# A change to a kernel

A Trainium2 kernel in Tile. Each change is traced through the code before it is run; then its result is given, and at the end why.

## The inputs

From the reference program:

~~~python
D_MODEL = 1024
BATCH = 1
SEQ = 1024
DEPTH = 2
HEAD_DIM = 64
SB_HEADS = 8
SB_WIDTH = SB_HEADS * HEAD_DIM
NSA_HEADS = 8
NSA_KV_HEADS = 2
NSA_GROUP = NSA_HEADS // NSA_KV_HEADS
NSA_WIDTH = NSA_HEADS * HEAD_DIM
NSA_KV_WIDTH = NSA_KV_HEADS * HEAD_DIM
CMP_LEN = 32
CMP_STRIDE = 16
CMP_HIDDEN = 128
SLC_BLOCK = 64
SLC_TOPK = 8
WINDOW = 256
Q_BLOCK = 128
ROPE_THETA = 10000.0
EPS = 1e-6
NEG = -1e30
FORCE = 1e4
IN_SIZES = (SB_WIDTH, SB_WIDTH, SB_WIDTH, SB_WIDTH,
            NSA_WIDTH, NSA_KV_WIDTH, NSA_KV_WIDTH, NSA_KV_WIDTH, NSA_KV_WIDTH, NSA_KV_WIDTH, NSA_KV_WIDTH,
            NSA_WIDTH, 3 * NSA_HEADS, D_MODEL, D_MODEL)
N_IN = sum(IN_SIZES)
kernel_name = "hybrid_stickbreaking_nsa_adaln"
_drawn_inputs = setup_inputs
def setup_inputs(seed: int = 0) -> dict:
    key = jax.random.key(seed)
    ks = jax.random.split(key, 24)
    L, D, d = DEPTH, D_MODEL, HEAD_DIM
    nrm = lambda k, shape, s: jax.random.normal(k, shape, jnp.float32) * s
    return {
        "x": nrm(ks[0], (BATCH, SEQ, D), 1.0),
        "c": nrm(ks[1], (BATCH, D), 1.0),
        "ada_w": nrm(ks[2], (L, D, 3 * D), 0.5 * D ** -0.5),
        "ada_b": nrm(ks[3], (L, 3 * D), 0.01),
        "norm_g": 1.0 + nrm(ks[4], (L, D), 0.02),
        "w_in": nrm(ks[5], (L, D, N_IN), D ** -0.5),
        "q_norm_g": 1.0 + nrm(ks[6], (L, d), 0.02),
        "kc_norm_g": 1.0 + nrm(ks[7], (L, d), 0.02),
        "ks_norm_g": 1.0 + nrm(ks[8], (L, d), 0.02),
        "kw_norm_g": 1.0 + nrm(ks[9], (L, d), 0.02),
        "cmp_pe_k": nrm(ks[10], (L, CMP_LEN, d), 0.1),
        "cmp_w1_k": nrm(ks[11], (L, CMP_LEN * d, CMP_HIDDEN), (CMP_LEN * d) ** -0.5),
        "cmp_w2_k": nrm(ks[12], (L, CMP_HIDDEN, d), CMP_HIDDEN ** -0.5),
        "cmp_pe_v": nrm(ks[13], (L, CMP_LEN, d), 0.1),
        "cmp_w1_v": nrm(ks[14], (L, CMP_LEN * d, CMP_HIDDEN), (CMP_LEN * d) ** -0.5),
        "cmp_w2_v": nrm(ks[15], (L, CMP_HIDDEN, d), CMP_HIDDEN ** -0.5),
        "w_proj_a": nrm(ks[16], (L, SB_WIDTH, D), SB_WIDTH ** -0.5),
        "w_proj_b": nrm(ks[17], (L, NSA_WIDTH, D), NSA_WIDTH ** -0.5),
        "w_out": nrm(ks[18], (L, D, D), D ** -0.5),
    }
def setup_inputs(seed=0):
    import zlib
    import numpy as np
    out = dict(_drawn_inputs(seed))
    spreads = {}
    factors = {'ada_b': 8.0,
     'norm_g': 8.0,
     'q_norm_g': 8.0,
     'kc_norm_g': 8.0,
     'ks_norm_g': 8.0,
     'kw_norm_g': 8.0,
     'cmp_pe_k': 8.0,
     'cmp_w1_k': 5.159,
     'cmp_w2_k': 4.986,
     'cmp_pe_v': 8.0}
    for name, (base, spread) in spreads.items():
        noise = np.random.default_rng([zlib.crc32(name.encode()), seed]).standard_normal(out[name].shape)
        drawn = base * np.exp(spread * noise) if base else spread * noise
        out[name] = __import__('jax').numpy.asarray(drawn.astype(out[name].dtype))
    for name, factor in factors.items():
        out[name] = (out[name] * factor).astype(out[name].dtype)
    return out
~~~

## The kernel

This version passes the check below. Parts that the changes do not touch are left out, as marked.

~~~python
import numpy as np
import concourse.bass as bass
from concourse import mybir
F32 = mybir.dt.float32
F32R = mybir.dt.float32r
BF16 = mybir.dt.bfloat16
I32 = mybir.dt.int32
AF = mybir.ActivationFunctionType
ALU = mybir.AluOpType
AX = mybir.AxisListType
PSUM = bass.MemoryType.PSUM
DRAM = bass.MemoryType.DRAM
P = 128
S = 1024
D = 1024
KD = D // P
NT = S // P
HD = 64
NEG = -1e30
EPS = 1e-6
N_IN = 5912
SBQ, SBK, SBV, SBZ = 0, 512, 1024, 1536
NQ, KC, VC, KS, VS, KW, VW = 2048, 2560, 2688, 2816, 2944, 3072, 3200
NZ, NG, MA, MB = 3328, 3840, 3864, 4888
CONST_COLS = {}
def make_consts():
    parts = []
    def put(name, a):
        a = np.asarray(a, np.float32).reshape(P, -1)
        start = sum(x.shape[1] for x in parts)
        CONST_COLS[name] = (start, start + a.shape[1])
        parts.append(a)
# ... lines 33 to 52 left out
    half = HD // 2
    freq = (10000.0 ** (-np.arange(half, dtype=np.float64) / half)).astype(np.float32)
    def table(pos):
        ang = (pos.astype(np.float32)[..., None] * freq).astype(np.float32).astype(np.float64)
        return np.cos(ang).astype(np.float32), np.sin(ang).astype(np.float32)
# ... lines 58 to 65 left out
CONSTS = make_consts()
NCONST = CONSTS.shape[1]
class Trunk:
    def __init__(self, tc, I, O, depth=2, dbg=None):
        self.tc, self.nc, self.I, self.O, self.depth = tc, tc.nc, I, O, depth
        self.dbg = dbg or {}
        self.n = 0
        self.fill = []
        self.debt = 0.0
        self.clock, self.seq, self.later = 0.0, 0, []
        self.plan, self.at, self.loaded = [], 0, {}
        self.tail = 0.1
        self.nsa_ratio = 1.05
        self.sb_ratio = 1.5
    def tl(self, pool, shape, dt, tag, **k):
        self.n += 1
        return pool.tile(list(shape), dt, tag=tag, name=f"{tag}_{self.n}", **k)
    def cst(self, name):
        a, b = CONST_COLS[name]
        return self.consts[:, a - P:b - P]
    def load_consts(self):
        nc = self.nc
        nc.sync.dma_start(self.consts, self.I["consts"][:, P:])
        nc.vector.tensor_copy(self.identb, self.ident)
        nc.vector.tensor_copy(self.mask["m_strict"], self.cst("m_strict"))
        nc.vector.tensor_copy(self.mask["m_causal"], self.cst("b_win")[:, 256:384])
    def split(self, src, hi, lo):
        nc = self.nc
        nc.scalar.copy(hi, src)
        nc.vector.tensor_tensor(lo, src, hi.bitcast(F32), ALU.subtract)
# ... lines 96 to 129 left out
    def split_raw(self, raw):
        n = raw.shape[2]
        w = self.tl(self.wpool, [P, 2, 2, 280], F32R, "w", bufs=6)
        self.split(raw, w[:, 0, :, :n], w[:, 1, :, :n])
        return w
    def load_group(self, srcs, ncols):
        return [self.split_raw(raw) for raw in self.load_raw(srcs, ncols)]
    def mm3_gen(self, ps, pairs, cost):
        nc = self.nc
        n = len(pairs)
        for x, ((lh, ll), (rh, rl)) in enumerate(pairs):
            nc.tensor.matmul(ps, lh, rh, start=(x == 0), stop=False)
            yield cost
            nc.tensor.matmul(ps, lh, rl, start=False, stop=False)
            yield cost
            nc.tensor.matmul(ps, ll, rh, start=False, stop=(x == n - 1))
            yield cost
    def t_pairs(self, w, u, half, act, ks=range(KD)):
        hi, lo = act[half]
        return [((w[k // 2][:, 0, k % 2, u * P:u * P + P], w[k // 2][:, 1, k % 2, u * P:u * P + P]),
                 (hi[:, k, :], lo[:, k, :])) for k in ks]
    def n_pairs(self, w, t, act, ncols):
        hi, lo = act[t // 4]
        sl = slice(t % 4 * P, t % 4 * P + P)
        return [((hi[:, k, sl], lo[:, k, sl]),
                 (w[k // 2][:, 0, k % 2, :ncols], w[k // 2][:, 1, k % 2, :ncols])) for k in range(KD)]
    def t_unit(self, w, u, half, act, ks=range(KD)):
        ps = self.tl(self.pproj, [P, 512], F32, "proj", bufs=2)
        self.run_gen(self.mm3_gen(ps, self.t_pairs(w, u, half, act, ks), 0.213))
        return ps
    def n_unit(self, w, t, act, ncols):
        ps = self.tl(self.pproj, [P, 512], F32, "proj", bufs=2)[:, :ncols]
        self.run_gen(self.mm3_gen(ps, self.n_pairs(w, t, act, ncols), 0.000417 * ncols))
        return ps
    def tick(self, us):
        self.clock += us
        while self.later and self.later[0][0] <= self.clock:
            self.later.pop(0)[2]()
    def defer(self, us, f):
        self.seq += 1
        self.later.append((self.clock + us, self.seq, f))
        self.later.sort(key=lambda x: x[:2])
    def flush(self):
        while self.later:
            self.clock = max(self.clock, self.later[0][0])
            self.later.pop(0)[2]()
    def run_gen(self, gen):
        for c in gen:
            self.tick(c)
    def prefetch(self, n=1):
        for x in range(self.at, self.at + n):
            if x < len(self.plan) and x not in self.loaded:
                self.loaded[x] = self.plan[x]()
    def take(self, ahead=1):
        self.prefetch(1 + ahead)
        self.at += 1
        return self.loaded.pop(self.at - 1)
    def pump(self, us):
        self.debt += us
        while self.debt > 0 and self.fill:
            try:
                c = next(self.fill[0][1])
                self.debt -= c
                self.tick(c)
            except StopIteration:
                self.fill.pop(0)
        if not self.fill:
            self.debt = 0.0
    def drain_fill(self, kind=None):
        while any(kind in (None, k) for k, _ in self.fill):
            self.run_gen(self.fill.pop(0)[1])
        self.debt = 0.0
    def run_jobs(self, jobs, ratio):
        for n in range(len(jobs) + 1):
            B = jobs[n - 1][1] if n else []
            A = jobs[n][0] if n < len(jobs) else []
            us = (jobs[n - 1][2] if n else 2.0) * ratio
            merged = []
            for x in range(max(len(A), len(B))):
                merged += A[x:x + 1] + B[x:x + 1]
            for f in merged:
                f()
                self.pump(us * (1 - self.tail) / len(merged))
            self.pump(us * self.tail)
    def run(self):
        tc, nc, I = self.tc, self.nc, self.I
        with tc.tile_pool(name="const", bufs=1) as cp, \
                tc.tile_pool(name="big", bufs=1) as self.big, \
                tc.tile_pool(name="wpool", bufs=1) as self.wpool, \
                tc.tile_pool(name="stage", bufs=2) as self.stage, \
                tc.tile_pool(name="lay", bufs=1) as self.lay, \
                tc.tile_pool(name="dram", bufs=1, space=DRAM) as self.dram, \
                tc.tile_pool(name="pproj", bufs=1, space=PSUM) as self.pproj, \
                tc.tile_pool(name="psc", bufs=1, space=PSUM) as self.psc, \
                tc.tile_pool(name="ptr", bufs=1, space=PSUM) as self.ptr, \
                tc.tile_pool(name="pav", bufs=1, space=PSUM) as self.pav:
            self.consts = self.tl(cp, [P, NCONST - P], F32, "consts")
            self.ident = self.tl(cp, [P, P], F32, "ident")
            nc.sync.dma_start(self.ident, I["consts"][:, 0:P])
            self.ones = self.tl(cp, [P, P], F32, "ones")
            nc.vector.memset(self.ones, 1.0)
# ... lines 231 to 242 left out
    def silu_c(self, pool):
        nc = self.nc
        c = self.tl(pool, [P, KD], F32, "c")
        nc.sync.dma_start(c, self.I["c"].rearrange("o (k p) -> p (o k)", p=P))
        sg = self.tl(pool, [P, KD], F32, "csg")
        nc.scalar.activation(sg, c, AF.Sigmoid)
        nc.vector.tensor_tensor(sg, sg, c, ALU.mult)
        return sg
    def mod_part(self, pool, l, part, sc, tag, steps):
        nc = self.nc
        acc = self.tl(pool, [P, D], F32, tag, bufs=1)
        def step(k):
            a = self.tl(pool, [P, D], F32, "ada", bufs=2)
            nc.sync.dma_start(a, self.I["ada_w"][l, k * P:(k + 1) * P, part * D:(part + 1) * D])
            if k == 0:
                nc.vector.tensor_scalar(acc, a, sc[:, 0:1], None, ALU.mult)
            else:
                nc.vector.scalar_tensor_tensor(acc, a, sc[:, k:k + 1], acc, ALU.mult, ALU.add)
# ... lines 261 to 263 left out
    def mod_cols(self, acc, pool=None, tag="proj", bufs=2, k0=0, k1=KD):
        ps = self.tl(pool or self.pproj, [P, 512], F32, tag, bufs=bufs)
        for k in range(k0, k1):
            self.nc.tensor.matmul(ps[:, k:k + 1], acc[:, k * P:(k + 1) * P], self.ones[:, 0:1], start=True, stop=True)
        return ps[:, 0:KD]
    def mod_ab(self, l, pool, steps):
        nc, I = self.nc, self.I
        sc = self.silu_c(pool)
        B = self.tl(self.lay, [P, KD], F32, "Bcol", bufs=2)
        A = self.tl(self.lay, [P, KD], F32, "Acol", bufs=2)
        ab = self.tl(pool, [P, 2, KD], F32, "adab")
        gn = self.tl(pool, [P, KD], F32, "gn")
        nc.sync.dma_start(ab, I["ada_b"][l, 0:2 * D].rearrange("(s k p) -> p s k", p=P, s=2))
        nc.sync.dma_start(gn, I["norm_g"][l].rearrange("(k p) -> p k", p=P))
        self.mods[l] = (A, B)
        def fin(part, ps):
            if part == 1:
                nc.vector.scalar_tensor_tensor(A, ps, 1.0, ab[:, 1], ALU.add, ALU.add)
                nc.vector.tensor_tensor(A, A, gn, ALU.mult)
            else:
                nc.vector.tensor_tensor(B, ps, ab[:, 0], ALU.add)
        acc = [self.mod_part(pool, l, part, sc, f"acc{part}", steps) for part in (1, 0)]
        def cols():
            for part, x in zip((1, 0), acc):
                fin(part, self.mod_cols(x))
        return cols
    def mod_gate(self, l, pool, steps):
        nc, I = self.nc, self.I
        sc = self.silu_c(pool)
        gate = self.tl(self.lay, [P, D], F32, "gate")
        nc.sync.dma_start(gate, I["ada_b"][l, 2 * D:3 * D].partition_broadcast(P))
        acc = self.mod_part(pool, l, 2, sc, "acc2", steps)
        def rows():
            for h in range(2):
                ps = self.tl(self.pproj, [P, 512], F32, "proj", bufs=2)
                nc.tensor.matmul(ps, self.ones, acc[:, h * 512:(h + 1) * 512], start=True, stop=True)
                nc.vector.tensor_tensor(gate[:, h * 512:(h + 1) * 512], ps, gate[:, h * 512:(h + 1) * 512], ALU.add)
        return gate, rows
    def act_half(self, half):
        return (self.tl(self.big, [P, KD, 512], F32R, f"acthi{half}"),
                self.tl(self.big, [P, KD, 512], F32R, f"actlo{half}"))
    def norm_rows(self, pool, xs, tag, on_pool=False):
        nc = self.nc
        n = len(xs)
        ss = self.tl(pool, [P, n], F32, tag + "ss")
        for t, x in enumerate(xs):
            junk = self.tl(pool, [P, D], BF16, "junk")
            nc.scalar.activation(junk, x, AF.Square, accum_out=ss[:, t:t + 1])
        r = self.rsqrt(pool, ss, n, 1.0 / D, tag, on_pool)
        for t, x in enumerate(xs):
            nc.vector.tensor_scalar(x, x, r[:, t:t + 1], None, ALU.mult)
    def norm_t(self, xs, k):
        ps = self.tl(self.ptr, [P, 512], F32, "tr", bufs=2)
        for t in range(4):
            self.nc.tensor.transpose(ps[:, t * P:(t + 1) * P], xs[t][:, k * P:(k + 1) * P], self.ident)
        return ps
    def modulate(self, pool, src, a, b, hi, lo, bufs=2, on_scalar=False):
        nc = self.nc
        h = self.tl(pool, [P, 512], F32, "h32", bufs=bufs)
        if on_scalar:
            nc.scalar.activation(h, src, AF.Identity, scale=a, bias=b)
            nc.scalar.copy(hi, h)
        else:
            nc.vector.tensor_scalar(h, src, a, b, ALU.mult, ALU.add)
            nc.scalar.activation(hi, src, AF.Identity, scale=a, bias=b)
        return lambda: nc.vector.tensor_tensor(lo, h, hi.bitcast(F32), ALU.subtract)
    def norm_first(self):
        tc, nc, I = self.tc, self.nc, self.I
        rope = self.open_rope(0)
        with tc.tile_pool(name="norm0", bufs=1, reuse_waits="tile") as pool:
            A = self.tl(self.lay, [P, KD], F32, "Acol", bufs=2)
            B = self.tl(self.lay, [P, KD], F32, "Bcol", bufs=2)
            ab = self.tl(pool, [P, 2, KD], F32, "adab")
            gn = self.tl(pool, [P, KD], F32, "gn")
            ada = {}
            acc = [self.tl(pool, [P, D], F32, f"acc{part}") for part in range(2)]
            def load_x(half):
                xs = []
                for t in range(4):
                    x = self.tl(pool, [P, D], F32, "x", bufs=4)
                    nc.sync.dma_start(x, I["x"][(half * 4 + t) * P:(half * 4 + t + 1) * P, :])
                    xs.append(x)
                return xs
            def load_ada(part):
                for k in range(KD):
                    a = self.tl(pool, [P, D], F32, "ada", bufs=4)
                    nc.sync.dma_start(a, I["ada_w"][0, k * P:(k + 1) * P, part * D:part * D + D])
                    ada[part, k] = a
            def add(part, k0, k1):
                for k in range(k0, k1):
                    if k == 0:
                        nc.vector.tensor_scalar(acc[part], ada[part, k], sc[:, 0:1], None, ALU.mult)
                    else:
                        nc.vector.scalar_tensor_tensor(acc[part], ada[part, k], sc[:, k:k + 1], acc[part],
                                                       ALU.mult, ALU.add)
            def square(half, t, on_scalar=True):
                junk = self.tl(pool, [P, D], BF16, "junk")
                s = ss[half][:, t:t + 1]
                if on_scalar:
                    nc.scalar.activation(junk, xs[half][t], AF.Square, accum_out=s)
                else:
                    nc.vector.tensor_tensor_reduce(junk, xs[half][t], xs[half][t], 1.0, 0.0, ALU.mult, ALU.add, s)
            def mm(half, k):
                hi, lo = act[half]
                for u in range(2):
                    for x, (l, r) in enumerate(((0, hi), (0, lo), (1, hi))):
                        nc.tensor.matmul(ps[half][u], w[k // 2][:, l, k % 2, u * P:u * P + P], r[:, k],
                                         start=(k == 0 and x == 0), stop=(k == KD - 1 and x == 2))
            def chunks(half, src, between):
                hi, lo = act[half]
# ... lines 374 to 384 left out
            sc = self.silu_c(pool)
            nc.sync.dma_start(ab, I["ada_b"][0, 0:2 * D].rearrange("(s k p) -> p s k", p=P, s=2))
            nc.sync.dma_start(gn, I["norm_g"][0].rearrange("(k p) -> p k", p=P))
            xs = [load_x(0)]
            ss = [self.tl(pool, [P, 4], F32, f"ss{h}") for h in range(2)]
# ... lines 390 to 404 left out
            nc.vector.scalar_tensor_tensor(A, p1, 1.0, ab[:, 1], ALU.add, ALU.add)
            nc.vector.tensor_tensor(A, A, gn, ALU.mult)
            raws = list(self.plan.pop(0)())
            load_ada(0)
            add(0, 0, KD)
            w = [self.split_raw(x) for x in raws[:2]]
            for h in range(0, KD, 4):
                pb = self.mod_cols(acc[0], self.pav if h else self.psc, "av" if h else "sc", 1 if h else 3, h, h + 4)
                nc.vector.tensor_tensor(B[:, h:h + 4], pb[:, h:h + 4], ab[:, 0, h:h + 4], ALU.add)
            w += [self.split_raw(x) for x in raws[2:]]
            xs.append(load_x(1))
            nr = {}
            def newton():
                nr[1] = self.rsqrt(pool, ss[1], 4, 1.0 / D, "nr1")
            def scale(t):
                if t % 2:
                    nc.scalar.mul(xs[1][t], xs[1][t], nr[1][:, t:t + 1])
                else:
                    nc.vector.tensor_scalar(xs[1][t], xs[1][t], nr[1][:, t:t + 1], None, ALU.mult)
            chunks(0, lambda k: raw0[:, k], {
                0: [lambda: square(1, 0)], 1: [lambda: square(1, 1, False)], 2: [lambda: square(1, 2)],
                3: [lambda: square(1, 3, False), newton], 6: [lambda: scale(0), lambda: scale(1)],
                7: [lambda: scale(2), lambda: scale(3)]})
            chunks(1, lambda k: self.norm_t(xs[1], k), {})
            self.load_consts()
            rope()
        self.mods[0] = (A, B)
        self.first = ps
        return act
    def norm_half(self, l, pool, x4, half):
        nc = self.nc
        A, B = self.mods[l]
        xs = [x4[:, t] for t in range(4)]
        self.norm_rows(pool, xs, "nr")
        hi, lo = self.act_half(half)
        def chunk(k):
            self.modulate(pool, self.norm_t(xs, k), A[:, k:k + 1], B[:, k:k + 1], hi[:, k], lo[:, k])()
        for k in range(KD):
            self.defer(6.0 + 1.0 * k, lambda k=k: chunk(k))
        return hi, lo
    def rope_table(self, pool, l, names, cos, sin, nt, tag):
        nc = self.nc
        kinds = len(names)
        g = self.tl(pool, [P, kinds, HD], F32, tag + "g")
        for x, (nm, scale) in enumerate(names):
            nc.sync.dma_start(g[:, x], self.I[nm][l].partition_broadcast(P))
            if scale != 1.0:
                nc.gpsimd.tensor_scalar(g[:, x], g[:, x], scale, None, ALU.mult)
        rt = self.tl(pool, [P, 2, nt, kinds, HD], F32, tag + "t")
        cos = cos.rearrange("p (t d) -> p t d", d=32)
        sin = sin.rearrange("p (t d) -> p t d", d=32)
        gn = self.tl(pool, [P, 2, HD], F32, "gn")[:, :kinds]
        nc.gpsimd.tensor_scalar(gn, g, -1.0, None, ALU.mult)
        for x in range(kinds):
            g1 = g[:, x:x + 1, 0:32].to_broadcast([P, nt, 32])
            g2 = g[:, x:x + 1, 32:64].to_broadcast([P, nt, 32])
            n2 = gn[:, x:x + 1, 32:64].to_broadcast([P, nt, 32])
            nc.gpsimd.tensor_tensor(rt[:, 0, :, x, 0:32], cos, g1, ALU.mult)
            nc.gpsimd.tensor_tensor(rt[:, 0, :, x, 32:64], cos, g2, ALU.mult)
            nc.gpsimd.tensor_tensor(rt[:, 1, :, x, 0:32], sin, n2, ALU.mult)
            nc.gpsimd.tensor_tensor(rt[:, 1, :, x, 32:64], sin, g1, ALU.mult)
        return rt
    def open_rope(self, l):
        self.rope_pool = self.tc.tile_pool(name=f"rope{l}", bufs=1, reuse_waits="tile")
        pool = self.rope_pool.__enter__()
        def tables():
            rk = self.rope_table(pool, l, (("ks_norm_g", 1.0), ("kw_norm_g", 1.0)),
                                 self.cst("cos"), self.cst("sin"), NT, "rk")
            rq = self.rope_table(pool, l, (("q_norm_g", HD ** -0.5),), self.cst("cos"), self.cst("sin"), NT, "rq")
            rc = self.rope_table(pool, l, (("kc_norm_g", 1.0),), self.cst("cos_c"), self.cst("sin_c"), 1, "rc")
            self.rope = (rk, rq, rc)
        return tables
    def rope_raw(self, pool, ps, rt, t, kinds, ss, tag, bufs):
        nc = self.nc
        nh = ps.shape[1] // HD
        per = nh // kinds
        x = self.tl(pool, [P, nh, HD], F32, tag + "x", bufs=2)
        nc.scalar.copy(x, ps.rearrange("p (h d) -> p h d", d=HD))
        t1 = self.tl(pool, [P, nh, HD], F32, tag + "t1", bufs=2)
        nc.scalar.activation(t1, x, AF.Square)
        nc.vector.tensor_reduce(ss, t1, AX.X, ALU.add)
        t2 = self.tl(pool, [P, nh, HD], F32, tag + "t2", bufs=bufs)
        for kd in range(kinds):
            h = slice(kd * per, (kd + 1) * per)
            A = rt[:, 0, t, kd:kd + 1].to_broadcast([P, per, HD])
            nc.vector.tensor_tensor(t2[:, h], x[:, h], A, ALU.mult)
            for o in range(2):
                B = rt[:, 1, t, kd:kd + 1, o * 32:o * 32 + 32].to_broadcast([P, per, 32])
                nc.vector.tensor_tensor(t1[:, h, o * 32:o * 32 + 32], x[:, h, 32 - o * 32:64 - o * 32], B, ALU.mult)
        nc.vector.tensor_tensor(t2, t2, t1, ALU.add)
        return t2
    def pair(self):
        return self.tl(self.stage, [P, 2, 512], F32R, "s2")
    def compress_in(self, ps, half, xs):
        st = self.pair().rearrange("p l (r m) -> p l r m", r=2)
        self.split(ps.rearrange("p (m r) -> p r m", r=2), st[:, 0], st[:, 1])
        for g in range(2):
            for r in range(2):
                self.nc.gpsimd.dma_start(xs[r * 64:r * 64 + 64, :, g, half * 256:half * 256 + 256],
                                         st[g * 64:g * 64 + 64, :, r, :].bitcast(F32))
    def w1_group(self, l, kv):
        nc = self.nc
        w1 = self.I["cmp_w1_" + kv][l].rearrange("(j p) h -> p j h", p=P)
        ws = []
        for a in range(4):
            raw = self.tl(self.wpool, [P, 2, 280], F32, "raw", bufs=4)
            rv = raw[:, :, 0:256].rearrange("p k (a b) -> p k a b", b=P)
            for kk in range(2):
                nc.sync.dma_start(rv[:, kk], w1[:, a * 4 + kk * 2:a * 4 + kk * 2 + 2, :])
            w = self.tl(self.wpool, [P, 2, 2, 280], F32R, "w", bufs=6)
            self.split(raw[:, :, :256], w[:, 0, :, :256], w[:, 1, :, :256])
            ws.append(w)
        return ws
    def compress(self, pool, l, kv, xs, then):
        nc, I = self.nc, self.I
        pe = self.tl(pool, [16, P], F32, "pe")
        nc.sync.dma_start(pe, I["cmp_pe_" + kv][l].rearrange("(j r) d -> j (r d)", r=2))
        w2 = self.tl(pool, [P, HD], F32, "w2")
        nc.sync.dma_start(w2, I["cmp_w2_" + kv][l])
        pt = self.tl(self.ptr, [P, 512], F32, "tr", bufs=2)
        nc.tensor.transpose(pt[:, 0:16], pe, self.ident[0:16, 0:16])
# ... lines 526 to 543 left out
            def out():
                po = self.tl(self.pav, [P, 512], F32, "av", bufs=1)[:, 0:64]
                nc.tensor.matmul(po, u, w2, start=True, stop=True)
                then(po)
            self.defer(4.0, out)
        return hidden
    def early(self, l, act):
        tc, nc, I = self.tc, self.nc, self.I
        win = I["w_in"][l].rearrange("(k p) n -> p k n", p=P)
        QK = self.QK
        with tc.tile_pool(name=f"early{l}", bufs=1, reuse_waits="tile") as pool:
            rtk, rtq, rtc = self.rope
            nc.gpsimd.memset(self.VCS.bitcast(F32), 0.0)
            w = None if self.first else self.take()
            xs = []
            for u in range(2):
                x = self.tl(pool, [P, 2, 3, 520], F32R, "xs", bufs=2)
                nc.gpsimd.memset(x[:, :, 0:2, 512:520].bitcast(F32), 0.0)
                nc.gpsimd.memset(x[:, :, 2, :].bitcast(F32), 0.0)
                xs.append(x)
            for half in range(2):
                for u in range(2):
                    ps = self.first[half][u] if self.first else self.t_unit(w, u, half, act)
                    self.compress_in(ps, half, xs[u])
            def qk_unit(w, kinds, rt, row0):
                for th in range(2):
                    ss = self.tl(pool, [P, 16], F32, "rpss", bufs=2)
                    raw = []
                    for x in range(4):
                        t = th * 4 + x
                        ps = self.n_unit(w, t, act, 256)
                        raw.append(self.rope_raw(pool, ps, rt, t, kinds, ss[:, x * 4:x * 4 + 4], "rp", 6))
                    r = self.rsqrt(pool, ss, 16, 1.0 / HD, "rp")
                    for x in range(4):
                        nc.vector.tensor_tensor(raw[x], raw[x],
                                                r[:, x * 4:x * 4 + 4].unsqueeze(2).to_broadcast([P, 4, HD]), ALU.mult)
                    def store(raw=raw, th=th):
                        for tp in range(2):
# ... lines 582 to 590 left out
                            for a in range(2):
                                r = row0 + a * P
                                nc.sync.dma_start(QK[:, r:r + P, c:c + 256].rearrange("l p t -> p l t"),
                                                  st[:, :, a * 256:a * 256 + 256].bitcast(F32))
                    self.defer(6.0, store)
            self.first = None
            qk_unit(self.take(), 2, rtk, 1536)
            def got_k(pk):
                R = self.tl(pool, [P, 2, HD], F32, "Rc")
                ss = self.tl(pool, [P, 1], F32, "rcss")
                raw = self.rope_raw(pool, pk, rtc, 0, 1, ss, "rc", 1)
                r = self.rsqrt(pool, ss, 1, 1.0 / HD, "rc")
                for x in range(2):
                    nc.vector.tensor_scalar(R[:, x], raw[:, 0], r, None, ALU.mult)
                def store():
                    pt = self.tl(self.ptr, [P, 512], F32, "tr", bufs=2)
                    nc.tensor.transpose(pt[:, 0:P], R.rearrange("p a b -> p (a b)"), self.ident)
                    self.split(pt[:, 0:P], self.KCS[:, 0], self.KCS[:, 1])
                self.defer(6.0, store)
            def got_v(pv):
                vv = self.tl(pool, [P, 2, HD], F32R, "vv")
                self.split(pv, vv[:, 0], vv[:, 1])
                for g in range(2):
                    for par in range(2):
                        nc.gpsimd.dma_start(self.VCS[par * 64:par * 64 + 64, g, par, :],
                                            vv[g * 64:g * 64 + 64].bitcast(F32).rearrange("p a b -> p (a b)"))
            hid_k = self.compress(pool, l, "k", xs[0], got_k)
# ... lines 618 to 627 left out
            for z in range(4):
# ... lines 629 to 634 left out
                for u in range(2):
                    for half in range(2):
# ... lines 637 to 643 left out
                        del steps[:2]
                        r0 = z * 256 + u * 128
                        nc.sync.dma_start(self.SZ[r0:r0 + P, half * 512:half * 512 + 512], s)
            self.flush()
            gate_rows()
# ... lines 649 to 651 left out
    def store_v(self, ps, t, h0):
        nc = self.nc
        vt = self.pair()[:, 0].rearrange("p (h c) -> p h c", c=P)
        src = ps[:, 0:256].rearrange("p (h d) -> p h d", d=HD)
        self.split(src, vt[:, :, 0:64], vt[:, :, 64:128])
        nc.sync.dma_start(self.VD[t * P:(t + 1) * P, h0:h0 + 4, :], vt.bitcast(F32))
    def load_stack_k(self, pool, row, tag="kk"):
        nc = self.nc
        k = self.tl(pool, [P, 2, S], F32R, tag)
        src = self.QK[:, row:row + 64, :].rearrange("l d t -> d l t")
        nc.gpsimd.dma_start(k[0:64], src)
        nc.gpsimd.dma_start(k[64:128], src)
        return k
    def load_v(self, pool, h):
        v = self.tl(pool, [P, NT, P], F32R, "V")
        self.nc.gpsimd.dma_start(v, self.VD[:, h, :].rearrange("(t p) c -> p t c", p=P))
        return v
    def scores(self, q, k, c0, c1, masks):
        nc = self.nc
        n = c1 - c0
        ps = self.tl(self.psc, [P, 512], F32, "sc", bufs=3)[:, :n]
        nc.tensor.matmul(ps, q, k[:, 0, c0:c1], start=True, stop=False)
        nc.tensor.matmul(ps, q, k[:, 1, c0:c1], start=False, stop=not masks)
        for x, (c, m) in enumerate(masks):
            nc.tensor.matmul(ps[:, c - c0:c - c0 + P], self.identb, self.mask[m],
                             start=False, stop=(x == len(masks) - 1))
        return ps
    def transposed(self, pool, blocks):
# ... lines 680 to 688 left out
        for x in live:
            if runs and runs[-1][1] == x:
                runs[-1][1] = x + 1
            else:
# ... lines 693 to 695 left out
        return hi, lo
    def av(self, ps, items, first, last):
        nc = self.nc
        n = len(items)
        for x, (lhsT, hi, lo, (a, b), (c, d)) in enumerate(items):
            nc.tensor.matmul(ps[:, c:d], lhsT, hi[:, a:b], start=(first and x == 0), stop=False, skip_group_check=True)
            nc.tensor.matmul(ps[:, c:d], lhsT, lo[:, a:b], start=False, stop=(last and x == n - 1),
                             skip_group_check=True)
    def finish_pair(self, pool, o, row, m, gate_row):
        nc = self.nc
        sz = self.tl(pool, [P, 256], F32, "szl", bufs=1)
        nc.sync.dma_start(sz, self.SZ[gate_row:gate_row + P, m * 256:m * 256 + 256])
        nc.vector.tensor_tensor(o, o, sz, ALU.mult)
        nc.sync.dma_start(self.AD[row:row + P, m * 256:m * 256 + 256], o)
    def merge(self, pool, ps, o, par):
        nc = self.nc
        a = par * 64
        b = 64 - a
        t = self.tl(pool, [P, 256], F32, "mt", bufs=1)
        nc.scalar.copy(t[a:a + 64], ps[b:b + 64, 0:256])
        nc.vector.tensor_tensor(o[a:a + 64], ps[a:a + 64, 0:256], t[a:a + 64], ALU.add)
    def nsa(self, l):
        tc, nc = self.tc, self.nc
        with tc.tile_pool(name=f"nsa{l}", bufs=2, reuse_waits="tile") as pool:
            kv, qs, cmp = {}, {}, {}
            def load_kv(g):
                if g < 2:
                    kv[g] = (self.load_stack_k(pool, 1536 + g * 64), self.load_stack_k(pool, 1664 + g * 64),
                             self.load_v(pool, 8 + g), self.load_v(pool, 10 + g))
            def load_q(n):
                if n >= 8:
                    return
                g, m = n // 4, n % 4
                q = self.tl(pool, [P, 4, 256], F32R, "q")
                for hl in range(2):
                    nc.gpsimd.dma_start(
                        q[hl * 64:hl * 64 + 64],
                        self.QK[hl, 1024 + g * 256:1024 + g * 256 + 256, m * 256:m * 256 + 256]
                        .rearrange("(h d) t -> d h t", d=64))
                qs[n] = q
            def cmp_job(n):
                g, m = n // 4, n % 4
                st = {"sel": [None, None], "pg": [None, None]}
                cmp[n] = st
                return ([lambda x=x: self.nsa_cmp(pool, g, m, x, qs[n], st) for x in range(2)],
                        [lambda: self.nsa_cmp_t(pool, st)], 1.5)
            def head_job(n, h, st):
                g, m = n // 4, n % 4
                hs = {}
                A, B = [], []
                if h == 0:
                    A.append(lambda: load_q(n + 1))
                if m == 3 and h == 3:
                    A.append(lambda: load_kv(g + 1))
                for x in range(2):
# ... lines 751 to 753 left out
                def fin():
                    if h % 2 == 0:
                        st["o"] = self.tl(pool, [P, 256], F32, "o")
                    self.merge(pool, hs["ps"], st["o"], h % 2)
                    if h % 2 == 1:
                        hd = g * 4 + h - 1
                        self.finish_pair(pool, st["o"], 512 + hd * 64, m, hd * 64)
# ... lines 761 to 807 left out
    def nsa_cmp_t(self, pool, st):
        pt = self.tl(self.ptr, [P, 512], F32, "tr", bufs=2)
        for x in range(2):
            for hp in range(2):
                self.nc.tensor.transpose(pt[:, hp * 256 + x * P:hp * 256 + x * P + P],
                                         st["pg"][x][:, hp * 2:hp * 2 + 2].rearrange("p a b -> p (a b)"), self.ident)
        st["ch"] = self.tl(pool, [P, 512], F32R, "ch")
        st["cl"] = self.tl(pool, [P, 512], F32R, "cl")
        self.split(pt, st["ch"], st["cl"])
    def nsa_select(self, pool, i, p, nn):
        nc = self.nc
        im = self.tl(pool, [P, 72], F32, "im", bufs=1)
        nc.gpsimd.memset(im, 0.0)
        nc.vector.tensor_reduce(im[:, 1:1 + nn], p.rearrange("p h n -> p n h"), AX.X, ALU.add)
        b = self.tl(pool, [P, 16], F32, "ib")
# ... lines 823 to 840 left out
        def begin():
            hs["e", x] = self.tl(pool, [P, S], F32, "E", bufs=4)
            hs["w", x] = self.tl(pool, [P, 384], F32, "ew", bufs=4)
            hs["mx", x] = self.tl(pool, [P, 3], F32, "mx", bufs=4)
            if x == 0:
                hs["rs"] = self.tl(pool, [P, 2, 2], F32, "rs")
            return q()[:, h, x * P:x * P + P]
        def row():
            qt = begin()
            ps = self.scores(qt, kv()[0], 0, nk, [])
            nc.vector.tensor_tensor_reduce(hs["e", x][:, 0:nk], ps, self.cst("b_row")[:, 512 - nk:512], 1.0, -3e38,
                                           ALU.add, ALU.max, hs["mx", x][:, 1:2])
        def half(c):
            qt = begin() if c == 0 else q()[:, h, x * P:x * P + P]
            c1 = min(nk, c * 512 + 512)
            b = c1 - c * 512
            mx = hs["mx", x]
            ps = self.scores(qt, kv()[0], c * 512, c1, [(i * P, "m_causal")] if c == 1 else [])
            bias = cm["sel"][x][:, c * 8:c * 8 + b // 64].unsqueeze(2).to_broadcast([P, b // 64, 64])
            nc.vector.tensor_tensor_reduce(
                hs["e", x][:, c * 512:c1].rearrange("p (a b) -> p a b", b=64),
                ps.rearrange("p (a b) -> p a b", b=64), bias, 1.0,
                -3e38 if c == 0 else mx[:, 0:1], ALU.add, ALU.max, mx[:, c:c + 1])
        def win():
            e, ew, mx, rs = hs["e", x], hs["w", x], hs["mx", x], hs["rs"]
            ps = self.scores(q()[:, h, x * P:x * P + P], kv()[1], k0, nk, [])
            nc.vector.tensor_tensor_reduce(ew[:, 0:n], ps, self.cst("b_win")[:, 384 - n:384], 1.0, -3e38,
                                           ALU.add, ALU.max, mx[:, 2:3])
            nc.vector.tensor_scalar(mx[:, 1:3], mx[:, 1:3], -1.0, None, ALU.mult)
            nc.scalar.activation(e[:, 0:nk], e[:, 0:nk], AF.Exp, bias=mx[:, 1:2], accum_out=rs[:, 0, x:x + 1])
            nc.scalar.activation(ew[:, 0:n], ew[:, 0:n], AF.Exp, bias=mx[:, 2:3], accum_out=rs[:, 1, x:x + 1])
# ... lines 872 to 889 left out
        def wb(kt, x):
            i = 2 * m + x
            k0 = max(0, i - 2)
            return hs["w", x][:, (kt - k0) * P:(kt - k0) * P + P]
# ... lines 894 to 918 left out
    def pipeline(self, pool, stages, ps, first):
        tr = {}
        n = len(stages)
        def t(a):
            tr[a] = self.transposed(pool, stages[a][0]())
        def c(a):
            hi, lo = tr.pop(a)
            self.av(ps(), [(v, hi, lo, r, o) for v, r, o in stages[a][1]()], first and a == 0, a == n - 1)
        out = []
        for a in range(n + 1):
# ... lines 929 to 933 left out
    def sb(self, l):
        tc, nc = self.tc, self.nc
        with tc.tile_pool(name=f"sb{l}", bufs=2, reuse_waits="tile") as pool:
            qkv = {}
            def load(head):
                if head >= 8:
                    return
                k = self.load_stack_k(pool, 512 + head * 64)
                v = self.load_v(pool, head)
                q = self.tl(pool, [P, S], F32R, "q")
                for hl in range(2):
                    nc.gpsimd.dma_start(q[hl * 64:hl * 64 + 64], self.QK[hl, head * 64:head * 64 + 64, :])
                qkv[head] = (q, k, v)
            def job(head, m, st):
                hs = {}
                A, B = [], []
                for x in range(2):
                    A += self.sb_scores(pool, m, x, lambda: qkv[head], hs)
                def begin():
                    if m == 0:
                        load(head + 1)
                    hs["ps"] = self.tl(self.pav, [P, 512], F32, "av", bufs=1)
# ... lines 956 to 959 left out
                def fin():
                    if head % 2 == 0:
                        st[m] = self.tl(pool, [P, 256], F32, f"o{m}", bufs=1)
                    self.merge(pool, hs["ps"], st[m], head % 2)
                    if head % 2 == 1:
                        self.finish_pair(pool, st[m], head // 2 * 128, m, 512 + head // 2 * 128)
# ... lines 966 to 974 left out
    def sb_scores(self, pool, m, x, qkv, hs):
# ... lines 976 to 978 left out
        def chunk(c0):
            q, k, _ = qkv()
            if c0 == 0:
                hs["e", x] = self.tl(pool, [P, S], F32, "E", bufs=4)
                hs["c", x] = self.tl(pool, [P, S + 8], F32, "C", bufs=3)
                nc.gpsimd.memset(hs["c", x][:, nk:nk + 1], 1.0)
            e, c = hs["e", x], hs["c", x]
            c1 = min(nk, c0 + 512)
            ps = self.scores(q[:, i * P:i * P + P], k, c0, c1, [(i * P, "m_strict")] if c1 == nk else [])
            nc.scalar.activation(c[:, c0:c1], ps, AF.Sigmoid, scale=-(HD ** -0.5))
            nc.scalar.activation(e[:, c0:c1], ps, AF.Sigmoid, scale=HD ** -0.5)
            if c1 == nk:
                rev = c[:, nk - 1::-1]
# ... lines 992 to 994 left out
    def queue_projections(self, l, act):
        nc = self.nc
        def t_group(what, r0):
            w = self.take()
            for u in range(2):
                for half in range(2):
                    ps = self.tl(self.pproj, [P, 512], F32, "proj", bufs=2)
                    yield from self.mm3_gen(ps, self.t_pairs(w, u, half, act), 0.213)
                    r = slice(r0 + u * P, r0 + u * P + P)
                    c = slice(half * 512, half * 512 + 512)
                    if what == "qk":
                        s = self.pair()
                        self.split(ps, s[:, 0], s[:, 1])
                        nc.sync.dma_start(self.QK[:, r, c].rearrange("l p t -> p l t"), s.bitcast(F32))
                    else:
                        s = self.tl(self.stage, [P, 512], F32, "sz")
                        nc.scalar.copy(s, ps)
                        nc.sync.dma_start(self.MD[r, c], s)
        def v_group(h0):
            w = self.take()
            for t in range(NT):
                ps = self.tl(self.pproj, [P, 512], F32, "proj", bufs=2)[:, 0:256]
                yield from self.mm3_gen(ps, self.n_pairs(w, t, act, 256), 0.107)
                self.store_v(ps, t, h0)
# ... lines 1019 to 1022 left out
    def plan_layer(self, l):
        I = self.I
        win = I["w_in"][l].rearrange("(k p) n -> p k n", p=P)
        def cols(c0):
            return lambda: self.load_group(lambda kc: [(win[:, kc:kc + 2, c0:c0 + 256], 0, 256, 0)], 256)
        def raw(c0):
            return lambda: self.load_raw(lambda kc: [(win[:, kc:kc + 2, c0:c0 + 256], 0, 256, 0)], 256)
        def kv(c0, gates):
            def f(kc):
                r = [(win[:, kc:kc + 2, c0:c0 + 512].rearrange("p k (s c) -> p k s c", c=256)[:, :, :, 0:128],
                      0, 256, 128)]
                if gates:
                    r.append((win[:, kc:kc + 2, NG:NG + 24], 256, 280, 0))
                return r
            return lambda: self.load_group(f, 280 if gates else 256)
        pa = I["w_proj_a"][l].rearrange("(k p) n -> p k n", p=P)
        pb = I["w_proj_b"][l].rearrange("(k p) n -> p k n", p=P)
        wo = I["w_out"][l].rearrange("(k p) n -> p k n", p=P)
        def proj(c0):
            return lambda: self.load_group(
                lambda kc: [((pa if kc < 4 else pb)[:, kc % 4:kc % 4 + 2, c0:c0 + 256], 0, 256, 0)], 256)
        def outp(c0):
            return lambda: self.load_group(lambda kc: [(wo[:, kc:kc + 2, c0:c0 + 256], 0, 256, 0)], 256)
        p = [raw(KC) if l == 0 else cols(KC), kv(KS, False), kv(VS, True), lambda: self.w1_group(l, "k"), cols(NQ),
             lambda: self.w1_group(l, "v"), cols(NQ + 256)]
        p += [cols(c) for c in (NZ, NZ + 256, SBZ, SBZ + 256)]
        for a in range(2):
            p += [cols(SBK + a * 256), cols(SBQ + a * 256), cols(SBV + a * 256)]
        p += [cols(MA + a * 256) for a in range(8)]
        for _ in range(1 if l == self.depth - 1 else 2):
            p += [proj(c * 256) for c in range(4)] + [outp(c * 256) for c in range(4)]
        self.plan += p
    def output(self, l, xsrc, dst):
        tc, nc, I = self.tc, self.nc, self.I
        last = l == self.depth - 1
        ab = [self.act_half(half) for half in range(2)]
        def load(half):
            hi, lo = ab[half]
            for k0, k1 in ((4, 8), (0, 3), (3, 4)):
                nc.gpsimd.dma_start(lo[:, k0:k1, :].bitcast(F32), self.AD[k0 * P:k1 * P, half * 512:half * 512 + 512]
                                    .rearrange("(k p) t -> p k t", p=P))
                for k in range(k0, k1):
                    self.split(lo[:, k].bitcast(F32), hi[:, k], lo[:, k])
        load(0)
        nxt = []
        rope = None if last else self.open_rope(l + 1)
        with tc.tile_pool(name=f"out{l}", bufs=1, reuse_waits="tile") as pool:
            if rope:
                rope()
            for halves in ([(0, 1)] if last else [(0,), (1,)]):
                y = {h: (self.tl(pool, [P, KD, 512], F32R, f"yh{h if last else 0}"),
                         self.tl(pool, [P, KD, 512], F32R, f"yl{h if last else 0}")) for h in halves}
                for u2 in range(4):
                    c0 = u2 * 256
                    w = self.take()
                    for u in range(2):
                        for half in halves:
                            self.y_unit(pool, w, u, half, ab, c0 + u * P, y[half], u2 * 2 + u)
                            if u2 == 0 and u == 0 and half == 0:
                                with tc.issue_after(self.gt.ins):
                                    load(1)
                x4 = None if last else self.tl(pool, [P, 4, D], F32, "x4")
                for c in range(4):
                    c0 = c * 256
                    w = self.take()
                    for half in halves:
                        for t4 in range(4):
                            t = half * 4 + t4
                            xr = self.tl(pool, [P, 256], F32, "xr", bufs=2)
                            nc.sync.dma_start(xr, xsrc[t * P:(t + 1) * P, c0:c0 + 256])
                            ps = self.n_unit(w, t4, [y[half]], 256)
                            r = self.tl(pool, [P, 256], F32, "res", bufs=2)
                            nc.vector.tensor_tensor(r, ps, self.gate[:, c0:c0 + 256], ALU.mult)
                            o = r if last else x4[:, t4, c0:c0 + 256]
                            nc.vector.tensor_tensor(o, r, xr, ALU.add)
                            nc.sync.dma_start(dst[t * P:(t + 1) * P, c0:c0 + 256], o)
                if not last:
                    nxt.append(self.norm_half(l + 1, pool, x4, halves[0]))
            self.flush()
        return nxt
    def y_unit(self, pool, w, u, half, ab, r0, y, ku):
        nc = self.nc
        t = []
        for x, ks in ((1, range(4, 8)), (0, range(0, 4))):
            gt = self.tl(pool, [P, 512], F32, "gt", bufs=4)
            self.gt = nc.gpsimd.dma_start(gt, self.MD[x * D + r0:x * D + r0 + P, half * 512:half * 512 + 512])
            nc.scalar.activation(gt, gt, AF.Sigmoid)
            ps = self.t_unit(w, u, half, ab, ks)
            nc.vector.tensor_tensor(gt, ps, gt, ALU.mult)
            t.append(gt)
        nc.vector.tensor_tensor(t[0], t[0], t[1], ALU.add)
        self.split(t[0], y[0][:, ku], y[1][:, ku])
    def layer(self, l, act, xsrc, dst):
        self.QK = self.tl(self.dram, [2, 1792, S], F32, f"QK{l}")
        self.VD = self.tl(self.dram, [S, 12, P], F32, f"VD{l}")
        self.SZ = self.tl(self.dram, [1024, S], F32, f"SZ{l}")
        self.MD = self.tl(self.dram, [2048, S], F32, f"MD{l}")
        self.AD = self.tl(self.dram, [1024, S], F32, f"AD{l}")
        self.G = self.tl(self.lay, [P, NT, 24], F32, "G")
        self.KCS = self.tl(self.lay, [P, 2, P], F32R, "KCS")
        self.VCS = self.tl(self.lay, [P, 2, 2, P], F32R, "VCS")
        self.early(l, act)
        self.queue_projections(l, act)
        self.nsa(l)
        self.drain_fill("sb")
        self.sb(l)
        self.drain_fill()
        return self.output(l, xsrc, dst)
_INS = ["x", "c", "ada_w", "ada_b", "norm_g", "w_in", "q_norm_g", "kc_norm_g", "ks_norm_g", "kw_norm_g",
        "cmp_pe_k", "cmp_w1_k", "cmp_w2_k", "cmp_pe_v", "cmp_w1_v", "cmp_w2_v", "w_proj_a", "w_proj_b", "w_out"]
def build(nc, arrays):
    import concourse.tile as tile
    aps = {k: nc.dram_tensor(f"in_{k}", a.shape, mybir.dt.from_np(a.dtype), kind="ExternalInput").ap()
           for k, a in arrays.items()}
    out = nc.dram_tensor("out_0", (S, D), F32, kind="ExternalOutput").ap()
    with tile.TileContext(nc) as tc:
        Trunk(tc, aps, {"out": out}, depth=arrays["w_in"].shape[0]).run()
def kernel(**inputs):
    import concourse.bacc as bacc
    from concourse.bass_utils import run_bass_kernel_spmd
    nc = bacc.Bacc("TRN2", target_bir_lowering=False, num_devices=1)
    arrays = {k: np.ascontiguousarray(inputs[k]) for k in _INS}
    arrays["x"] = arrays["x"].reshape(S, D)
    arrays["consts"] = CONSTS
    build(nc, arrays)
    r = run_bass_kernel_spmd(nc, [{f"in_{k}": a for k, a in arrays.items()}], core_ids=[0])
    return r.results[0]["out_0"].reshape(1, S, D)
~~~

## The check

Each version is built for the chip and then run in the instruction-level simulator with its race detector on. The run must end, and the outputs must be finite and agree with the reference within bounds. A version can fail by a data race, a semaphore race, a deadlock, NaN or inf, wrong values, a read of memory that it has not written, or a refusal by the build. The simulator fills memory that was never written with NaN and refuses most reads of bytes that still belong to an earlier tile. Tile gives a tile its slot at its first write; tiles of one tag take their slots in the order in which the code first writes them, while other ready work may be reordered; a deadlock over slots is found when the kernel is built. The race detector takes semaphore waits and drains, with what follows from them, as order. Queue order serves between TensorE's matmuls and transposes, except in the row-tile case below; on another engine it does not order a compute instruction's write after an earlier compute instruction's read, whatever the distance. It also counts as data races, when nothing orders them, two engines on one PSUM bank and 32-partition quadrant, reads included; two matmuls from different row tiles of one tiling mode into one bank and quadrant; and two Pool instructions in which different Q7 cores both read or both write the same 16 partitions, the cores being counted from each operand's start partition. A wait on an engine's compute instruction covers its earlier compute instructions. Most reads of SBUF or PSUM bytes last written under another tensor's name are refused, padding included.

## Change 1, to the kernel above

~~~diff
--- before.py
+++ after.py
@@ -449,20 +449,20 @@
         for x, (nm, scale) in enumerate(names):
             nc.sync.dma_start(g[:, x], self.I[nm][l].partition_broadcast(P))
             if scale != 1.0:
-                nc.gpsimd.tensor_scalar(g[:, x], g[:, x], scale, None, ALU.mult)
+                nc.vector.tensor_scalar(g[:, x], g[:, x], scale, None, ALU.mult)
         rt = self.tl(pool, [P, 2, nt, kinds, HD], F32, tag + "t")
         cos = cos.rearrange("p (t d) -> p t d", d=32)
         sin = sin.rearrange("p (t d) -> p t d", d=32)
         gn = self.tl(pool, [P, 2, HD], F32, "gn")[:, :kinds]
-        nc.gpsimd.tensor_scalar(gn, g, -1.0, None, ALU.mult)
+        nc.vector.tensor_scalar(gn, g, -1.0, None, ALU.mult)
         for x in range(kinds):
             g1 = g[:, x:x + 1, 0:32].to_broadcast([P, nt, 32])
             g2 = g[:, x:x + 1, 32:64].to_broadcast([P, nt, 32])
             n2 = gn[:, x:x + 1, 32:64].to_broadcast([P, nt, 32])
-            nc.gpsimd.tensor_tensor(rt[:, 0, :, x, 0:32], cos, g1, ALU.mult)
-            nc.gpsimd.tensor_tensor(rt[:, 0, :, x, 32:64], cos, g2, ALU.mult)
-            nc.gpsimd.tensor_tensor(rt[:, 1, :, x, 0:32], sin, n2, ALU.mult)
-            nc.gpsimd.tensor_tensor(rt[:, 1, :, x, 32:64], sin, g1, ALU.mult)
+            nc.vector.tensor_tensor(rt[:, 0, :, x, 0:32], cos, g1, ALU.mult)
+            nc.vector.tensor_tensor(rt[:, 0, :, x, 32:64], cos, g2, ALU.mult)
+            nc.vector.tensor_tensor(rt[:, 1, :, x, 0:32], sin, n2, ALU.mult)
+            nc.vector.tensor_tensor(rt[:, 1, :, x, 32:64], sin, g1, ALU.mult)
         return rt
     def open_rope(self, l):
         self.rope_pool = self.tc.tile_pool(name=f"rope{l}", bufs=1, reuse_waits="tile")
@@ -1078,7 +1078,7 @@
                     for u in range(2):
                         for half in halves:
                             self.y_unit(pool, w, u, half, ab, c0 + u * P, y[half], u2 * 2 + u)
-                            if u2 == 0 and u == 0 and half == 0:
+                            if u2 == 0 and u == 1 and half == 0:
                                 with tc.issue_after(self.gt.ins):
                                     load(1)
                 x4 = None if last else self.tl(pool, [P, 4, D], F32, "x4")
@@ -1105,7 +1105,7 @@
         t = []
         for x, ks in ((1, range(4, 8)), (0, range(0, 4))):
             gt = self.tl(pool, [P, 512], F32, "gt", bufs=4)
-            self.gt = nc.gpsimd.dma_start(gt, self.MD[x * D + r0:x * D + r0 + P, half * 512:half * 512 + 512])
+            self.gt = (nc.gpsimd if ku < 2 else nc.sync).dma_start(gt, self.MD[x * D + r0:x * D + r0 + P, half * 512:half * 512 + 512])
             nc.scalar.activation(gt, gt, AF.Sigmoid)
             ps = self.t_unit(w, u, half, ab, ks)
             nc.vector.tensor_tensor(gt, ps, gt, ALU.mult)
~~~

### Trace

1. The diff, hunk by hunk.
 - Hunk 1, `rope_table`: the scale of `g[:, x]`, the negation into `gn`, and four multiplies per kind move from Pool to VectorE. Buffers: `g` (tag rkg/rqg/rcg), `gn`, `rt`, and the `cos`/`sin` slices of `consts`.
 - Hunk 2, `output`: the trigger for `load(1)` moves from `u == 0` to `u == 1`, within `u2 == 0`, `half == 0`.
 - Hunk 3, `y_unit`: the `gt` load is issued from Pool when `ku < 2` and from SP otherwise. Buffers: tag "gt", bufs=4, and `MD` in DRAM.

2. Hunk 1, legality. `g` is [P, kinds, 64] F32 in SBUF, and `gn` is a `[:, :kinds]` slice of [P, 2, 64]. `cos` is `consts` viewed as [P, nt, 32], and `g1` is `g[:, x:x+1, 0:32]` broadcast to [P, nt, 32] with step 0 over nt. The output `rt[:, 0, :, x, 0:32]` is [P, nt, 32] with step kinds*64 over nt. Every operand starts at partition 0, so the two SBUF inputs share a quadrant and the hang condition for VectorE does not apply. `rope_raw` already runs VectorE `tensor_tensor` with `to_broadcast` operands of like rank. fp32 is supported on VectorE, and the patterns fit.

3. Hunk 1, order. Could a VectorE read of `g` come before its DMA, or a read of `gn` before the write to it? Dependencies are tracked per tile access whatever the engine, and the waits are generated from them. The in-place scale of `g` (rq only, one kind) reads and writes the same bytes in one instruction, element by element, at the same address, so a two-port mode changes nothing there.

4. `gn` has bufs=1 in the rope pool and is first written by three calls in turn (rk, rq, rc). The write in rq waits for the release of rk's `gn`, which comes after the two `n2` multiplies. All of these are now on VectorE, in code order: rk gn, 8 multiplies, rq scale, rq gn, 4 multiplies, rc gn, 4 multiplies. Can a slot wait form a cycle? rq's gn needs only rk's multiplies, which need rk's `rt` slot (tag rkt, one tile) and `consts`. No later instruction is needed. With kinds=1, `gn[:, :1]` is the part written and the only part read, so no unwritten bytes are touched. Whether a same-engine write after an earlier read needs a semaphore is for the generated waits, which cover WAR through the slot release.

5. Order at layer 0: `rope()` in `norm_first` is called after `self.load_consts()`, so `consts` is written first in the code. At layer 1: `rope()` is called at the start of the `out0` pool, before the y units. VectorE's queue now holds 18 more instructions there. Do they wait on something that only later VectorE work frees? Their inputs are `consts` and the g DMAs. The rope1 pool is opened by `open_rope(l + 1)` in `output`; its space has to come from regions freed by earlier pools (sb0 and others), whose accessors come earlier in the code. The lines that close `self.rope_pool` for layer 0 are not printed (early's end is left out), but opening and closing are unchanged by the diff. Earlier instructions do not depend on the rope1 tables. VectorE's place in the order therefore creates no cycle from the visible lines.

6. Hunk 2. `self.gt` is the instruction returned by the last `gt` load in `y_unit`. In the old code, after `(u2=0,u=0,half=0)` it is the Pool DMA for x=0, ku=0. In the new code with layer 0 (`halves=(0,)` first): units run u=0 half 0, u=1 half 0, then `load(1)`. `self.gt` comes from ku = 0*2+1 = 1, and `ku < 2` holds, so it is a Pool DMA. `issue_after` adds edges from instructions on `ins`'s engine, Pool, which is the queue of the `nc.gpsimd.dma_start(lo...)` calls in `load`. The order is still meaningful.

7. Does anything read `ab[1]` before `load(1)` writes it? Layer 0, `halves=(0,)`: `y_unit(..., half=0, ab)` uses `act[0]` only. `load(1)` is traced in that pass after u=1; the second pass `halves=(1,)` reads `ab[1]` much later. In that second pass the condition has `half == 0` false, so there is no repeat load. Layer 1 (`last`), `halves=(0, 1)`: the loop is u=0: half 0, half 1; u=1: half 0, then the trigger. So `y_unit(u=0, half=1)` is traced before `load(1)`.

8. Following that call: `y_unit(pool, w, 0, 1, ab, 0, y[1], 0)` calls `self.t_unit(w, 0, 1, ab, range(4, 8))`. `t_pairs` takes `hi, lo = act[1]`, that is `ab[1]` = `acthi1`, `actlo1` from `act_half(1)`, newly created at the head of `output`. The matmul reads `hi[:, 4, :]` and `lo[:, 4, :]`. Does anything write these tiles under these names earlier? `act_half` only calls `self.tl`; writers are `load(1)` (the gpsimd DMA into `lo`, then `split` into `hi`), and only there. `load(0)` writes `ab[0]`. In the old code the trigger at u=0, half 0 came before u=0, half 1, so `load(1)` preceded the read in the trace. That precedence is now lost for one unit: 8 k chunks, 24 matmuls.

9. What is then met? At trace time the dependency hook sees a read of a tile with no earlier write. The tile gets its slot at its first write, which is `load(1)`, later in code. The slot (tag `acthi1`, big pool, bufs=1) holds the earlier layer-1 `act` tile of the same tag, made in `norm_half` through `act_half(1)` and read by `queue_projections`. So the read is of a tile not yet written, either refused when built as a tile without a slot, or run in the simulator against bytes of the earlier tile or NaN. Could a deadlock come instead: a read waiting for the allocation, which waits for a write queued behind it? `load(1)`'s DMA carries an edge after `self.gt` of (u=1, half 0), whose slot (bufs=4; two per unit, so the third unit's tiles wait for the first unit's) could be released without unit two. Pages do not state how a read before the write is handled, but the category that fits the fault is a read of memory not written.

10. Hunk 3: for `ku >= 2` the SP queue loads `gt`. `MD` was written by `nc.sync.dma_start(self.MD...)`; the read-after-write wait is generated from the tracked DRAM tile. `gt` F32 to F32 has no cast, so HWDGE is legal. 128 partitions of 2 KiB rows are few descriptors. The `AF.Sigmoid` in place waits for the DMA. This closes.

11. Weighing. Hunks 1 and 3 close. Hunk 2 leaves the last layer's unit (u2=0, u=0, half=1) reading `acthi1`/`actlo1` before any write in trace order, certain on every schedule. The forecast is a failure as a read of never-written memory or of an earlier tile's bytes; a deadlock found at build or a refusal are the lesser alternatives.

Verdict before the run: it reads memory that it has not written, or goes out of bounds (chance of passing: 3 in 100).

### Result

The version read memory that it had not written, or went out of bounds.

~~~text
RuntimeError: Attempt to read data for sbuf tensor acthi1_4984_23781 (id: 3483) accessed memory that's potentially conflicting with
  - acthi1_2722_13190 (line 82, 
~~~

## Trying a fix

Step 8 found it: acthi1_4984_23781 (id 3483) is read before `load(1)`, while its bytes still belong to acthi1_2722_13190; the message is cut at line 82. Only the last layer needs the `u == 0` trigger; layer 0 keeps the later one. No other printed place slips likewise.

~~~diff
--- before.py
+++ after.py
@@ -1079,5 +1079,5 @@
                         for half in halves:
                             self.y_unit(pool, w, u, half, ab, c0 + u * P, y[half], u2 * 2 + u)
-                            if u2 == 0 and u == 1 and half == 0:
+                            if u2 == 0 and u == (0 if last else 1) and half == 0:
                                 with tc.issue_after(self.gt.ins):
                                     load(1)
~~~

With `last` true, `load(1)` now follows unit u=0, half 0 and precedes the first read of `ab[1]`. With `last` false it follows u=1, and `ab[1]` is read only in the second pass. Each layer still loads once, and `self.gt` is a Pool DMA in both cases (`ku` 0 or 1). No tile or space is added. The build already got past slot allocation; a race reported only after this read remains a small risk. Chance of passing: 93 in 100.

The patched version passed the check.

The run confirms that the repaired order passes with all three hunks present; the patched version was not run on a chip. The patch cures the fault: `load(1)` again comes before the last layer's first half-1 unit. It gives up the postponement in that layer and keeps it in layer 0. No run tested the `rope_table` or `gt` hunk alone, so neither is proven by itself.

## Why change 1 failed

The deciding rule, from the code and the message: a tile must be written in code order before its first read. In the first kernel `u == 0` put `load(1)` after the first unit, and so before any half-1 unit in either layer. By the code, a chip would multiply the earlier tile's activations into one unit of half 1 and give wrong values; this is inferred, since no version was run on a chip.

The trace in hindsight. Steps 7 and 8 decided it, by running the last layer's loop by hand. Step 5 is false in "VectorE's queue now holds 18 more instructions there": rk gives 1+8, rq 1+1+4, rc 1+4, so 20. Step 4 is false in "rq's gn needs only rk's multiplies": it also reads rq's `g`, so it needs that DMA and scale; no cycle follows. Step 9 left open a refusal, a deadlock or a read; the message settles it as a read of bytes of an earlier `acthi1` tile. Step 5 rested on unprinted lines for closing the rope pool. The patched version keeps the `rope_table` and `gt` changes and passed, which agrees with what steps 2 to 5 and 10 conclude, in the simulator only.

To carry over. When a deferred load is moved to a later trip of a loop, run that loop for every value of its bounds, here `(0,)`, `(1,)` and `(0, 1)`, and confirm that no unit between the old and new place reads the loaded tile.
